# A change to a kernel

A Trainium2 kernel in raw Bass. Each change is traced through the code before it is run; then its result is given, and at the end why.

## The inputs

From the reference program:

~~~python
D_MODEL = 1024
BATCH = 1
SEQ = 512
DEPTH = 2
PLE_DIM = 256
GRID_W = 64
Q_BLOCK = 128
ROPE_THETA = 10000.0
EPS = 1e-6
HEAD_DIM = 64
GQA_Q_HEADS = 4
GQA_KV_HEADS = 2
MLA_HEADS = 4
MLA_Q_RANK = 256
MLA_KV_RANK = 128
MLA_NOPE_DIM = 64
MLA_ROPE_DIM = 32
MLA_V_DIM = 64
S5_WIDTH = D_MODEL // 2
S5_GROUP_CH = 16
S5_GROUPS = S5_WIDTH // S5_GROUP_CH
S5_STATE = 64
GQA_WIDTH = GQA_Q_HEADS * HEAD_DIM
MLA_WIDTH = MLA_HEADS * MLA_V_DIM
MIX_WIDTH = GQA_WIDTH + MLA_WIDTH + S5_WIDTH
IN_WIDTHS = (GQA_Q_HEADS * HEAD_DIM, GQA_KV_HEADS * HEAD_DIM, GQA_KV_HEADS * HEAD_DIM,
             MLA_Q_RANK, MLA_KV_RANK, MLA_ROPE_DIM, S5_WIDTH)
IN_COLS = sum(IN_WIDTHS)
SPLIT_POINTS = tuple(sum(IN_WIDTHS[:k]) for k in range(1, len(IN_WIDTHS)))
N_KEYS = 128
N_EXPERTS = N_KEYS * N_KEYS
PEER_HEADS = 8
PEER_QUERY_DIM = 256
PEER_HALF = PEER_QUERY_DIM // 2
PEER_TOPK = 16
PEER_CHUNK = 128
kernel_name = 'hybrid_gqa_mla_s5_peer_encoder'
~~~

The reference program's inputs, by name, type and shape:

~~~text
x: float32 [1, 512, 1024]
p: float32 [2, 1, 512, 256]
mix_norm: float32 [2, 1024]
w_in: float32 [2, 1024, 1440]
gqa_q_norm: float32 [2, 64]
gqa_k_norm: float32 [2, 64]
mla_q_norm: float32 [2, 256]
w_mla_q_up: float32 [2, 256, 384]
mla_kv_norm: float32 [2, 128]
w_mla_kv_up: float32 [2, 128, 512]
s5_a_re: float32 [2, 2, 32, 64]
s5_a_im: float32 [2, 2, 32, 64]
s5_log_dt: float32 [2, 2, 32]
s5_b_re: float32 [2, 2, 32, 64, 16]
s5_b_im: float32 [2, 2, 32, 64, 16]
s5_c_re: float32 [2, 2, 32, 16, 64]
s5_c_im: float32 [2, 2, 32, 16, 64]
s5_d: float32 [2, 512]
w_glu: float32 [2, 512, 512]
b_glu: float32 [2, 512]
group_out_norm: float32 [2, 1024]
w_out: float32 [2, 1024, 1024]
ffn_norm: float32 [2, 1024]
w_peer_query: float32 [2, 1024, 2048]
peer_sub_keys: float32 [2, 2, 128, 128]
peer_down: float32 [2, 16384, 1024]
peer_up: float32 [2, 16384, 1024]
ple_norm: float32 [2, 1024]
w_ple_gate: float32 [2, 1024, 1024]
w_ple_proj: float32 [2, 256, 1024]
final_norm: float32 [1024]
~~~

## The kernel

This version passes the check below. Parts that the changes do not touch are left out, as marked.

~~~python
from contextlib import ExitStack
import numpy as np
import concourse.bass as bass
from concourse import mybir
F32 = mybir.dt.float32
BF16 = mybir.dt.bfloat16
U32 = mybir.dt.uint32
ALU = mybir.AluOpType
ACT = mybir.ActivationFunctionType
AX = mybir.AxisListType
P = 128
LAYERS = 2
T = 512
TT = T // P
D = 1024
DT = D // P
EPS = 1e-6
HD = 64
ROPE = 32
MD = HD + ROPE
G, CH, ST = 32, 16, 64
Q = 8
NK = T // Q
MT = G * CH // P
GM = G // MT
KEYS = 128
HEADS, TOPK = 8, 16
BLOCKS = 4
JB = KEYS // BLOCKS
BATCH = 8
BY_ACT = 4
MIX, GQ, GK, MQ, MKV, GROUP, FFN, PLE, FIN, BGLU, NVEC = 0, 8, 9, 10, 12, 13, 21, 29, 37, 45, 49
T_QA, T_KA, T_QL, T_KVL, T_U, T_VA = 0, 2, 3, 5, 6, 10
N_IN = 11
MAGIC = 12582912.0
TWO_PI = (6.28125, 0.0019350051879882812, 3.019916050561733e-07)
PI_SAFE = 3.1415925
class Phase:
    def __init__(self, nc, *names):
        self.nc, self.names = nc, names
    def __enter__(self):
        self.stack = ExitStack()
        self.sems = [self.stack.enter_context(self.nc.semaphore(n)) for n in self.names]
        return self
    def sb(self, name, shape, dt=F32):
        return self.stack.enter_context(self.nc.sbuf_tensor(name, shape, dt))
    def psum(self, name, shape):
        return self.stack.enter_context(self.nc.psum_tensor(name, shape, F32))
    def __exit__(self, *exc):
        if exc[0] is None:
            nc = self.nc
            nc.all_engine_barrier()
            for s in self.sems:
                nc.gpsimd.sem_clear(s)
            nc.all_engine_barrier()
        return self.stack.__exit__(*exc)
def linear(nc, name, tiles, k, width, weight, products, act_step=None, dve_step=None, banks=1):
    ring = 3
    with Phase(nc, *[f"{name}_weight{r}" for r in range(ring)], f"{name}_product", f"{name}_act",
# ... lines 60 to 64 left out
        with nc.Block() as block:
            @block.sync
            def _(sp):
                for i in range(tiles):
                    if i >= ring:
                        sp.wait_ge(s_product, i - ring + 1)
                    sp.dma_start(w[:, i % ring], weight(i)).then_inc(s_weight[i % ring], 16)
            @block.tensor
            def _(pe):
                for i in range(tiles):
                    pe.wait_ge(s_weight[i % ring], 16 * (i // ring + 1))
                    if i >= 2:
                        pe.wait_ge(s_free, i - 1)
                    products(i, ps[:, i % 2], w[:, i % ring]).then_inc(s_product, 1)
            @block.scalar
            def _(act):
                for i in range(tiles if act_step else 0):
                    act.wait_ge(s_product, i + 1)
                    if dve_step and i >= 2:
                        act.wait_ge(s_dve, i - 1)
                    act_step(act, i, ps[:, i % 2]).then_inc(s_act, 1)
            @block.vector
            def _(dve):
                for i in range(tiles if dve_step else 0):
                    if act_step:
                        dve.wait_ge(s_act, i + 1)
                    else:
                        dve.wait_ge(s_product, i + 1)
                    dve_step(dve, i, ps[:, i % 2]).then_inc(s_dve, 1)
# ... lines 94 to 104 left out
            def _(act):
                for i, (src, mean, _, _, _) in enumerate(groups):
                    if i:
                        act.wait_ge(s_sum, i)
                        act.wait_ge(s_out, i)
                    for j, tile in enumerate(src):
                        nc.scalar.activation(sq[:, j], tile, ACT.Square).then_inc(s_square, 1)
                    act.wait_ge(s_sum, i + 1)
                    nc.scalar.activation(root[:], ps[:, i % 2], ACT.Sqrt, bias=K.eps[:, 0:1],
                                         scale=1.0 / mean).then_inc(s_root, 1)
            @block.tensor
            def _(pe):
                for i, (src, _, ones, _, _) in enumerate(groups):
                    for j in range(len(src)):
                        pe.wait_ge(s_square, first[i] + j + 1)
                        last = nc.tensor.matmul(ps[:, i % 2], ones[:], sq[:, j], start=(j == 0),
                                                stop=(j == len(src) - 1))
                    last.then_inc(s_sum, 1)
            @block.vector
            def _(dve):
                for i, (src, _, _, gain, dst) in enumerate(groups):
                    dve.wait_ge(s_root, i + 1)
                    nc.vector.reciprocal(inv[:], root[:])
                    dve.drain()
                    for j, tile in enumerate(src):
                        last = nc.vector.scalar_tensor_tensor(
                            out=dst[j], in0=tile, scalar=K.vec[:, gain + j:gain + j + 1], in1=inv[:],
                            op0=ALU.mult, op1=ALU.mult)
                    last.then_inc(s_out, 1)
                    dve.drain()
# ... lines 135 to 139 left out
            def _(sp):
                sp.dma_start(K.h[:], x_t).then_inc(s_load, 16)
                sp.dma_start(K.const[:], const).then_inc(s_load, 16)
                sp.wait_ge(s_load, 32)
            @block.gpsimd
            def _(pool):
                nc.gpsimd.memset(K.ones[:], 1.0).then_inc(s_fill, 1)
                nc.gpsimd.memset(K.eps[:], EPS).then_inc(s_fill, 1)
def in_projection(nc, K, A, l, w_in, w_rope):
    def products(i, ps, w):
        if i < T_VA:
            for k in range(DT):
                last = nc.tensor.matmul(ps[:, 0], w[:, k], K.xn[:, k], start=(k == 0), stop=(k == DT - 1))
            return last
        for tt in range(TT):
            for k in range(DT):
                last = nc.tensor.matmul(ps[:, 0, tt * P:(tt + 1) * P], K.xn[:, k, tt * P:(tt + 1) * P],
                                        w[:, k], start=(k == 0), stop=(k == DT - 1))
        return last
    def out(act, i, ps):
        if T_U <= i < T_VA:
            return nc.scalar.copy(A.up[:, i - T_U].rearrange("p (q k) -> p q k", q=Q),
                                  ps[:, 0].rearrange("p (k q) -> p q k", q=Q))
        dst = (A.va[:].rearrange("p a b -> p (a b)") if i == T_VA else A.kvl[:] if i == T_KVL
               else A.ql[:, i - T_QL] if i >= T_QL else A.qka[:, i])
        return nc.scalar.copy(dst, ps[:, 0])
    linear(nc, "inproj", N_IN, DT, P, lambda i: w_in[l, i], products, act_step=out)
    def rope_products(i, ps, w):
        for k in range(DT):
            last = nc.tensor.matmul(ps[HD:MD, 0], w[:, k], K.xn[:, k], start=(k == 0), stop=(k == DT - 1))
        return last
    linear(nc, "inrope", 1, DT, ROPE, lambda i: w_rope[l], rope_products,
           act_step=lambda act, i, ps: nc.scalar.copy(A.kpe[HD:MD, :], ps[HD:MD, 0]))
def regroup(nc, name, scratch, chans, places, back):
    by_chan = scratch.rearrange("(m p) q k -> p m (q k)", p=P)
    by_place = scratch.rearrange("(g c) q k -> q c g k", c=CH)
    with Phase(nc, f"{name}_stored", f"{name}_loaded") as ph:
        s_stored, s_loaded = ph.sems
        with nc.Block() as block:
            @block.sync
            def _(sp):
                if not back:
                    sp.dma_start(by_chan, chans[:]).then_inc(s_stored, 16)
                    sp.wait_ge(s_stored, 16)
# ... lines 184 to 192 left out
def cmul(eng, out_r, out_i, a, b, tmp_r, tmp_i):
    eng.tensor_tensor(out_r, a[0], b[0], ALU.mult)
    eng.tensor_tensor(tmp_r, a[1], b[1], ALU.mult)
    eng.tensor_tensor(out_i, a[0], b[1], ALU.mult)
    eng.tensor_tensor(tmp_i, a[1], b[0], ALU.mult)
    eng.drain()
    eng.tensor_tensor(out_r, out_r, tmp_r, ALU.subtract)
    return eng.tensor_tensor(out_i, out_i, tmp_i, ALU.add)
def s5_tables(nc, S, l, s5_lam):
    H = ST
# ... lines 203 to 210 left out
            def _(sp):
                sp.dma_start(lam[:], s5_lam[l]).then_inc(s_load, 16)
            @block.scalar
            def _(act):
                act.wait_ge(s_load, 16)
                nc.scalar.activation(t[:, 0], lam[:, 2], ACT.Exp).then_inc(s_act, 1)
                act.wait_ge(s_dve, 1)
                nc.scalar.activation(t[:, 3], t[:, 1], ACT.Exp).then_inc(s_act, 1)
                act.wait_ge(s_dve, 2)
                nc.scalar.activation(t[:, 6], t[:, 4], ACT.Sin).then_inc(s_act, 1)
                nc.scalar.activation(t[:, 7], t[:, 5], ACT.Sin).then_inc(s_act, 1)
# ... lines 222 to 300 left out
            def _(sp):
                sp.dma_start(bc[:], s5_bc[l, m]).then_inc(s_load, 16)
                sp.dma_start(dd[:], s5_d[l, m]).then_inc(s_load, 16)
                sp.wait_ge(s_full, 1)
                for q in range(Q):
                    sp.dma_start(S.m0[q * CH:(q + 1) * CH, bass.ds(m * GM, GM), :],
                                 full[:, :, Q - 1 - q:2 * Q - 1 - q].rearrange("c g t d -> c g (t d)")
                                 ).then_inc(s_m0, 16)
                sp.wait_ge(s_m0, 16 * Q)
# ... lines 310 to 415 left out
            def _(act):
                act.wait_ge(s_done, 1)
                for r in range(2):
                    nc.scalar.copy(S.xq[ST:P, r], S.x[ST:P, :, r].rearrange("p k g -> p g k")[:, :, ::-1])
# ... lines 420 to 425 left out
            def _(pe):
                for m in range(MT):
                    if m >= 2:
                        pe.wait_ge(s_gelu, m - 1)
                    for gg in range(GM):
                        g = m * GM + gg
                        nc.tensor.matmul(ps[:, m % 2, gg], S.m0[:, g], S.ug[:, g], start=True, stop=False)
                        for r in range(2):
                            last = nc.tensor.matmul(ps[:, m % 2, gg],
                                                    S.qmap[:, r, g, 1:Q + 1].rearrange("p s c -> p (s c)"),
                                                    S.xq[:, r, g], start=False, stop=(r == 1))
                    last.then_inc(s_y, 1)
            @block.scalar
            def _(act):
                for m in range(MT):
                    act.wait_ge(s_y, m + 1)
                    nc.scalar.activation(z[:, m * GM:(m + 1) * GM], ps[:, m % 2],
                                         ACT.Gelu_apprx_tanh).then_inc(s_gelu, 1)
def s5_glu(nc, K, A, l, w_glu):
    with nc.sbuf_tensor("sig", [P, 2, T], F32) as sig:
        def products(i, ps, w):
            for k in range(MT):
                last = nc.tensor.matmul(ps[:, 0], w[:, k], A.up[:, k], start=(k == 0), stop=(k == MT - 1))
            return last
        def gate(act, i, ps):
            return nc.scalar.activation(sig[:, i % 2], ps[:, 0], ACT.Sigmoid, bias=K.vec[:, BGLU + i:BGLU + i + 1])
        def out(dve, i, ps):
            return nc.vector.tensor_tensor(
                A.mixed[:, 4 + i].rearrange("p (k q) -> p q k", q=Q),
                A.up[:, i].rearrange("p (q k) -> p q k", q=Q),
                sig[:, i % 2].rearrange("p (q k) -> p q k", q=Q), ALU.mult)
# ... lines 457 to 465 left out
            def _(sp):
                sp.dma_start(table[:], rope_a).then_inc(s_load, 16)
            @block.tensor
            def _(pe):
                for i in range(3):
                    nc.tensor.matmul(ps[:, i], K.turn_a[:], A.qka[:, i], start=True, stop=True).then_inc(s_turn, 1)
            @block.vector
            def _(dve):
                v = nc.vector
                dve.wait_ge(s_load, 16)
                for i in range(3):
                    dve.wait_ge(s_turn, i + 1)
                    v.tensor_tensor(t[:, 0], ps[:, i], table[:, 1], ALU.mult)
                    v.tensor_tensor(t[:, 1], A.qka[:, i], table[:, 0], ALU.mult)
                    dve.drain()
                    v.tensor_tensor(A.qka[:, i], t[:, 0], t[:, 1], ALU.add).then_inc(s_out, 1)
                    dve.drain()
# ... lines 483 to 495 left out
            def _(sp):
                sp.dma_start(wq[:], w_qup[l]).then_inc(s_load, 16)
                sp.dma_start(wkv[:], w_kvup[l]).then_inc(s_load, 16)
                sp.dma_start(table[rot], rope_b).then_inc(s_load, 16)
# ... lines 500 to 523 left out
            def _(act):
                for h in range(4):
                    act.wait_ge(s_q, h + 1)
                    nc.scalar.copy(A.qb[0:MD, h], ps_a[0:MD, h % 2]).then_inc(s_qout, 1)
                for h in range(4):
                    act.wait_ge(s_k, h + 1)
                    nc.scalar.copy(A.kb[0:HD, h], ps_a[0:HD, h % 2]).then_inc(s_kout, 1)
                act.wait_ge(s_v, 1)
                nc.scalar.copy(A.vb[:].rearrange("p a b -> p (a b)"),
                               ps_v[:].rearrange("p a b -> p (a b)")).then_inc(s_vout, 1)
# ... lines 534 to 548 left out
def attention(nc, K, A):
# ... lines 550 to 558 left out
    N = len(heads) * TT
    with Phase(nc, "att_score", "att_max", "att_exp", "att_norm", "att_turn", "att_turned", "att_value",
# ... lines 561 to 568 left out
        with nc.Block() as block:
            @block.tensor
            def _(pe):
                def turn(n):
                    pe.wait_ge(s_norm, n + 1)
                    if n >= 2:
                        pe.wait_ge(s_turned, n - 1)
                    for kt in range(TT):
                        last = nc.tensor.transpose(ps_t[:, n % 2, kt], w[:, n % 2, kt * P:(kt + 1) * P], K.ident[:])
                    last.then_inc(s_turn, 1)
                def values(h):
                    lo = (h % 2) * HD
                    pe.wait_ge(s_turned, TT * (h + 1))
                    if h >= 2:
                        pe.wait_ge(s_out, h - 1)
                    for kt in range(TT):
                        last = nc.tensor.matmul(ps_o[lo:lo + HD, h % 2], heads[h][2][kt], wt[:, h % 2, kt],
                                                start=(kt == 0), stop=(kt == TT - 1))
                    last.then_inc(s_value, 1)
                for n in range(N + 2):
# ... lines 589 to 594 left out
                    if n >= 2:
                        turn(n - 2)
                    if n >= 6 and (n - 6) % TT == 0:
                        values((n - 6) // TT)
                values(len(heads) - 1)
# ... lines 600 to 617 left out
            def _(act):
                def turned(n):
                    h, qt = divmod(n, TT)
                    act.wait_ge(s_turn, n + 1)
                    if h >= 2:
                        act.wait_ge(s_value, h - 1)
                    nc.scalar.copy(wt[:, h % 2, :, qt * P:(qt + 1) * P], ps_t[:, n % 2]).then_inc(s_turned, 1)
                def out(h):
                    lo = (h % 2) * HD
                    act.wait_ge(s_value, h + 1)
                    nc.scalar.copy(A.mixed[lo:lo + HD, h // 2], ps_o[lo:lo + HD, h % 2]).then_inc(s_out, 1)
                for n in range(N + 2):
# ... lines 630 to 636 left out
                    if n >= 2:
                        turned(n - 2)
                    if n >= 7 and (n - 7) % TT == 0:
                        out((n - 7) // TT)
                for h in range((N + 1 - 7) // TT + 1, len(heads)):
                    out(h)
def mix_out(nc, K, A, l, w_out):
    def products(i, ps, w):
        for k in range(DT):
            last = nc.tensor.matmul(ps[:, 0], w[:, k], A.mixed[:, k], start=(k == 0), stop=(k == DT - 1))
        return last
    linear(nc, "mixout", DT, DT, P, lambda i: w_out[l, i], products,
           dve_step=lambda dve, i, ps: nc.vector.tensor_tensor(K.h[:, i], K.h[:, i], ps[:, 0], ALU.add))
# ... lines 650 to 657 left out
            def _(sp):
                sp.dma_start(emb[:], p_t[l]).then_inc(s_load, 16)
                sp.wait_ge(s_load, 16)
        def products(i, ps, w):
            for k in range(DT):
                nc.tensor.matmul(ps[:, 0], w[:, k], K.xn[:, k], start=(k == 0), stop=(k == DT - 1))
            for k in range(2):
                last = nc.tensor.matmul(ps[:, 1], w[:, DT + k], emb[:, k], start=(k == 0), stop=(k == 1))
            return last
        def out(dve, i, ps):
            nc.vector.tensor_tensor(t[:, i % 2], gate[:, i % 2], ps[:, 1], ALU.mult)
            dve.drain()
            return nc.vector.tensor_tensor(K.h[:, i], K.h[:, i], t[:, i % 2], ALU.add)
# ... lines 671 to 673 left out
def peer(nc, K, l, w_query, sub_keys, down_t, up):
    GB = 2 * BATCH
    STEPS = 4
    TURNS = JB // STEPS
    VB = DT // 2
    names = (["w_query0", "w_query1", "sub_keys"] + [f"down{r}" for r in range(2)] + [f"up{r}" for r in range(STEPS)]
             + ["hidden", "gelu", "query", "query_out", "scores", "scores_out", "ranked", "shifted", "exped",
                "picked", "pick_turn", "pick_turned", "hot_i", "hot_j", "gate", "gated", "value", "added"])
    with Phase(nc, *["peer_" + n for n in names]) as ph:
        S = dict(zip(names, ph.sems))
        s_wq = [S["w_query0"], S["w_query1"]]
        s_down = [S[f"down{r}"] for r in range(2)]
        s_up = [S[f"up{r}"] for r in range(STEPS)]
        act_w = ph.sb("act_w", [P, JB, T])
        down_w = ph.sb("down_w", [P, 2, DT, P])
        up_w = ph.sb("up_w", [P, STEPS, VB * P])
        dist = ph.sb("dist", [P, 2, BY_ACT, KEYS], BF16)
        hot_i = ph.sb("hot_i", [P, 2, BATCH, KEYS])
        hot_j = ph.sb("hot_j", [P, 2, BATCH, JB])
        pick_a = ph.sb("pick_a", [P, 4 * BATCH])
        pick_v = ph.sb("pick_v", [P, 3, 4 * BATCH])
        pick_t = ph.sb("pick_t", [P, 3, T])
        ps_v = ph.psum("ps_val", [P, VB, T])
        ps_a = ph.psum("ps_hid", [P, 2, T])
        ps_g = ph.psum("ps_gate", [P, 2, GB, JB])
        other = ph.sb("act_o", [P, JB, T])
        room = [other[:].rearrange("p j t -> p (j t)"), 0]
        def carve(shape, dt=F32):
            n = int(np.prod(shape)) // (2 if dt == BF16 else 1)
            v = room[0][:, room[1]:room[1] + n]
            room[1] += n
            v = v if dt == F32 else v.bitcast(dt)
            names = "abcd"[:len(shape)]
            sizes = {c: s for c, s in zip(names[1:], shape[1:])}
            return v.rearrange(f"p ({' '.join(names)}) -> p {' '.join(names)}", **sizes) if len(shape) > 1 else v
        wq = carve([2, DT, 256])
        keys = carve([2, KEYS])
        qh = carve([2, 2, T])
        sc = [carve([TT * 2, KEYS]) for _ in range(2)]
        top = carve([TT * 2, TOPK])
        topi = carve([TT * 2, TOPK], U32)
        cand = carve([TT, TOPK * TOPK])
        best = carve([TT, TOPK])
        besti = carve([TT, TOPK], U32)
        rank = carve([2, TT, TOPK], U32)
        rankb = carve([2, TT, TOPK], BF16)
        keyb = carve([TT * 2, TOPK], BF16)
        eq = carve([TT, TOPK, TOPK], BF16)
        picks = carve([3, TT, P])
        sums = carve([TT, HEADS])
        assert room[1] <= JB * T
        wbuf = [act_w, other]
        with nc.Block() as block:
            @block.sync
            def _(sp):
                def down(q, j, n):
                    sp.dma_start(down_w[:, j % 2], down_t[l, bass.ds(q * JB + n, 1)].rearrange("o p k i -> p (o k) i")
                                 ).then_inc(s_down[j % 2], 16)
                def load_up(q, half, j, u):
                    sp.dma_start(up_w[:, u], up[l, bass.ds(q * JB + j, 1), half].rearrange("o p d -> p (o d)")
                                 ).then_inc(s_up[u], 16)
                def down_turn(q, it):
                    for u in range(STEPS):
                        n = it * STEPS + u
                        if not (isinstance(n, int) and q == 0 and n < 2):
                            sp.wait_ge(S["hidden"], q * JB + n - 1)
                        down(q, u, n)
                def up_turn(q, half, it):
                    base = (2 * q + half) * JB
                    for u in range(STEPS):
                        n = it * STEPS + u
                        if not (isinstance(n, int) and base == 0 and n < STEPS):
                            sp.wait_ge(S["value"], base + n - STEPS + 1)
                        load_up(q, half, n, u)
                def down_block(q):
                    down_turn(q, 0)
                    with sp.Fori(1, TURNS) as it:
                        down_turn(q, it)
                def up_block(q):
                    for half in range(2):
                        up_turn(q, half, 0)
                        with sp.Fori(1, TURNS) as it:
                            up_turn(q, half, it)
                down_block(0)
                for q in range(BLOCKS):
                    if q + 1 < BLOCKS:
                        down_block(q + 1)
                    up_block(q)
            @block.tensor
            def _(pe):
                def hidden(q, n, u):
                    pe.wait_ge(s_down[u % 2], 16 * ((q * JB + n - (u % 2)) // 2 + 1) if isinstance(n, int)
                               else 8 * q * JB + 8 * (n - (u % 2)) + 16)
                    if not (isinstance(n, int) and q * JB + n < 2):
                        pe.wait_ge(S["gelu"], q * JB + n - 1)
                    for k in range(DT):
                        last = nc.tensor.matmul(ps_a[:, u % 2], down_w[:, u % 2, k], K.xn[:, k], start=(k == 0),
                                                stop=(k == DT - 1))
                    last.then_inc(S["hidden"], 1)
                def value(q, half, n, u, first):
                    base = (2 * q + half) * JB
                    pe.wait_ge(s_up[u], (16 * ((base + n) // STEPS + 1)) if isinstance(n, int)
                               else 16 * (base // STEPS + 1) + 4 * (n - u))
                    for c in range(VB):
                        if first and 2 * q + half:
                            pe.wait_ge(S["added"], VB * (2 * q + half - 1) + c + 1)
                        rhs = wbuf[q % 2][:, bass.ds(n, 1)].rearrange("p o t -> p (o t)")
                        last = nc.tensor.matmul(ps_v[:, c], up_w[:, u, c * P:(c + 1) * P], rhs,
                                                start=first, stop=False, skip_group_check=True)
                    last.then_inc(S["value"], 1)
                def head(it, u):
                    h = it * 2 + u
                    first = isinstance(h, int) and h == 0
                    pe.wait_ge(s_wq[u], 16 * (it + 1))
                    for c in range(2):
                        if not first:
                            pe.wait_ge(S["query_out"], 2 * h - 1 + c)
                        for k in range(DT):
                            last = nc.tensor.matmul(ps_v[:, c], wq[:, u, k, c * P:(c + 1) * P], K.xn[:, k],
                                                    start=(k == 0), stop=(k == DT - 1))
                        last.then_inc(S["query"], 1)
                    pe.wait_ge(S["query_out"], 2 * h + 2)
                    if not first:
                        pe.wait_ge(S["scores_out"], h)
                    for tt in range(TT):
                        for c in range(2):
                            lo = (tt % 2) * 256 + c * P
                            last = nc.tensor.matmul(ps_v[:, 2 + tt // 2, lo:lo + P], qh[:, u, c, tt * P:(tt + 1) * P],
                                                    keys[:, c], start=True, stop=True)
                    last.then_inc(S["scores"], 1)
                def gates(q, quad, u):
                    if u % 2 == 0 and not (isinstance(quad, int) and q == 0 and quad == 0):
                        pe.wait_ge(S["gated"], q * (T // GB) + quad * 2 + u // 2 - 1)
                    pe.wait_ge(S["hot_i"], q * (T // BATCH) + quad * 4 + u + 1)
                    pe.wait_ge(S["hot_j"], q * (T // BATCH) + quad * 4 + u + 1)
                    for i in range(BATCH):
                        last = nc.tensor.matmul(ps_g[:, u // 2, (u % 2) * BATCH + i], hot_i[:, u % 2, i],
                                                hot_j[:, u % 2, i], start=True, stop=True)
                    last.then_inc(S["gate"], 1)
                def head_turn(it):
                    for u in range(2):
                        head(it, u)
                        for s in range(4):
                            hidden(0, it * 8 + u * 4 + s, s)
                pe.wait_ge(S["sub_keys"], 16)
                head_turn(0)
                with pe.Fori(1, HEADS // 2) as it:
                    head_turn(it)
                pe.wait_ge(S["picked"], 1)
                for n in range(3):
                    for tt in range(TT):
                        last = nc.tensor.transpose(ps_v[:, n, tt * P:(tt + 1) * P], picks[:, n, tt], K.ident[:])
                    last.then_inc(S["pick_turn"], 1)
                def loop(turn):
                    turn(0)
                    with pe.Fori(1, TURNS) as it:
                        turn(it)
                def second_block(it):
                    for u in range(STEPS):
                        hidden(1, it * STEPS + u, u)
                        for s in range(2):
                            gates(0, it * 2 + u // 2, (u % 2) * 2 + s)
                def value_turn(q, half, it):
                    for u in range(STEPS):
                        value(q, half, it * STEPS + u, u, isinstance(it, int) and u == 0)
                        if q + 1 < BLOCKS:
                            gates(q + 1, half * TURNS + it, u)
                def hidden_turn(q, it):
                    for u in range(STEPS):
                        hidden(q, it * STEPS + u, u)
                loop(second_block)
                pe.wait_ge(S["pick_turned"], 3)
                for q in range(BLOCKS):
                    pe.wait_ge(S["gated"], (q + 1) * (T // GB))
                    for half in range(2):
                        loop(lambda it: value_turn(q, half, it))
                    if q + 2 < BLOCKS:
                        loop(lambda it: hidden_turn(q + 2, it))
            @block.scalar
            def _(act):
                def gelu(q, n, u):
                    act.wait_ge(S["hidden"], q * JB + n + 1)
                    dst = wbuf[q % 2][:, bass.ds(n, 1)].rearrange("p o t -> p (o t)")
                    nc.scalar.activation(dst, ps_a[:, u % 2], ACT.Gelu_apprx_tanh).then_inc(S["gelu"], 1)
                def load_query(h, u):
                    act.dma_start(wq[:, u], w_query[l, bass.ds(h, 1)].rearrange("o p k c -> p (o k) c")
                                  ).then_inc(s_wq[u], 16)
                def first(it):
                    return isinstance(it, int) and it == 0
                def head(it, u, load):
                    h = it * 2 + u
                    for c in range(2):
                        act.wait_ge(S["query"], 2 * h + c + 1)
                        if not first(it):
                            act.wait_ge(S["scores"], h - 1)
                        nc.scalar.copy(qh[:, u, c], ps_v[:, c]).then_inc(S["query_out"], 1)
                    act.wait_ge(S["scores"], h + 1)
                    if load:
                        load_query(h + 2, u)
                    if not first(it):
                        act.wait_ge(S["ranked"], h - 1)
                    nc.scalar.copy(sc[u].rearrange("p a b -> p (a b)"),
                                   ps_v[:, 2:4].rearrange("p a b -> p (a b)")).then_inc(S["scores_out"], 1)
                def head_turn(it, load=True):
                    for u in range(2):
                        head(it, u, load)
                        for s in range(4):
                            gelu(0, it * 8 + u * 4 + s, s)
                act.dma_start(keys, sub_keys[l]).then_inc(S["sub_keys"], 16)
                for u in range(2):
                    load_query(u, u)
                head_turn(0)
                with act.Fori(1, HEADS // 2 - 1) as it:
                    head_turn(it)
                head_turn(HEADS // 2 - 1, load=False)
                act.wait_ge(S["shifted"], 1)
                nc.scalar.activation(picks[:, 2], picks[:, 2], ACT.Exp).then_inc(S["exped"], 1)
                for n in range(3):
                    act.wait_ge(S["pick_turn"], n + 1)
                    nc.scalar.mul(pick_t[:, n], ps_v[:, n], -1.0 if n == 0 else 1.0).then_inc(S["pick_turned"], 1)
                act.drain()
                def onehots(q, quad, u):
                    if u == 0:
                        nc.scalar.copy(pick_a[:], pick_t[:, 0, bass.ds(quad * 4 * BATCH, 4 * BATCH)])
                        act.drain()
                    if not (isinstance(quad, int) and q == 0 and quad == 0 and u < 2):
                        act.wait_ge(S["gate"], q * (T // BATCH) + quad * 4 + u - 1)
                    for i in range(BY_ACT):
                        t = u * BATCH + i
                        nc.scalar.activation(dist[:, u % 2, i], K.iota[:], ACT.Abs, bias=pick_a[:, t:t + 1])
                    act.drain()
                    nc.scalar.activation(hot_i[:, u % 2, 0:BY_ACT], dist[:, u % 2], ACT.Relu, bias=1.0,
                                         scale=-1.0).then_inc(S["hot_i"], 1)
                def second_block(it):
                    for u in range(STEPS):
                        gelu(1, it * STEPS + u, u)
                        for s in range(2):
                            onehots(0, it * 2 + u // 2, (u % 2) * 2 + s)
                second_block(0)
                with act.Fori(1, TURNS) as it:
                    second_block(it)
                for q in range(BLOCKS - 1):
                    with act.Fori(0, 2 * TURNS) as quad:
                        for u in range(4):
                            onehots(q + 1, quad, u)
                    if q + 2 < BLOCKS:
                        with act.Fori(0, TURNS) as it:
                            for u in range(STEPS):
                                gelu(q + 2, it * STEPS + u, u)
            @block.vector
            def _(dve):
                v = nc.vector
                NEG = -3.0e38
                def top16(values, out, index, rows):
                    for i in range(rows):
                        v.max(out[:, i, 0:8], values[:, i])
                    dve.drain()
                    for i in range(rows):
                        v.max_index(index[:, i, 0:8], out[:, i, 0:8], values[:, i])
                    for i in range(rows):
                        v.match_replace(values[:, i], out[:, i, 0:8], values[:, i], NEG)
                    dve.drain()
                    for i in range(rows):
                        v.max(out[:, i, 8:16], values[:, i])
                    dve.drain()
                    for i in range(rows):
                        v.max_index(index[:, i, 8:16], out[:, i, 8:16], values[:, i])
                    dve.drain()
                def head(it, u):
                    h = it * 2 + u
                    cols = bass.ds(h * TOPK, TOPK)
                    dve.wait_ge(S["scores_out"], h + 1)
                    v.tensor_copy(sums[:, 0, 0:1], sc[u][:, 0, 0:1])
                    top16(sc[u], top, topi, TT * 2)
                    v.tensor_copy(keyb, topi)
                    pair = top.rearrange("p (t c) k -> p t c k", c=2)
                    shape = [P, TT, TOPK, TOPK]
                    v.tensor_tensor(cand.rearrange("p t (a b) -> p t a b", b=TOPK),
                                    pair[:, :, 0].unsqueeze(3).broadcast_to(shape),
                                    pair[:, :, 1].unsqueeze(2).broadcast_to(shape), ALU.add)
                    dve.drain()
                    top16(cand, best, besti, TT)
                    v.tensor_scalar(rank[:, 0], besti, 4, None, ALU.logical_shift_right)
                    v.tensor_scalar(rank[:, 1], besti, 15, None, ALU.bitwise_and)
                    v.tensor_tensor(picks[:, 2, :, cols], best,
                                    best[:, :, 0:1].broadcast_to([P, TT, TOPK]), ALU.subtract)
                    dve.drain()
                    v.tensor_copy(rankb, rank)
                    dve.drain()
                    keypair = keyb.rearrange("p (t c) k -> p t c k", c=2)
                    iota16 = K.iotab[:, 0:TOPK].unsqueeze(1).unsqueeze(1).broadcast_to(shape)
                    for c in range(2):
                        v.tensor_tensor(eq, rankb[:, c].unsqueeze(3).broadcast_to(shape), iota16, ALU.is_equal)
                        dve.drain()
                        v.tensor_tensor(eq, eq, keypair[:, :, c].unsqueeze(2).broadcast_to(shape), ALU.mult)
                        dve.drain()
                        last = v.tensor_reduce(picks[:, c, :, cols], eq, AX.X, ALU.add)
                        dve.drain()
                    dve.sem_inc(S["ranked"], 1)
                v.tensor_copy(K.iotab[:], K.iota[:])
                dve.drain()
                for u in range(2):
                    head(0, u)
                with dve.Fori(1, HEADS // 2) as it:
                    for u in range(2):
                        head(it, u)
                dve.drain().then_inc(S["shifted"], 1)
                dve.wait_ge(S["exped"], 1)
                weights = picks[:, 2].rearrange("p t (h k) -> p t h k", k=TOPK)
                v.tensor_reduce(sums, weights, AX.X, ALU.add)
                dve.drain()
                v.reciprocal(sums, sums)
                dve.drain()
                v.tensor_tensor(weights, weights, sums.unsqueeze(3).broadcast_to([P, TT, HEADS, TOPK]),
                                ALU.mult).then_inc(S["picked"], 1)
                dve.wait_ge(S["pick_turned"], 3)
                def gate_quad(q, quad):
                    v.tensor_copy(pick_v[:], pick_t[:, :, bass.ds(quad * 4 * BATCH, 4 * BATCH)])
                    dve.drain()
                    for u in range(4):
                        if not (isinstance(quad, int) and q == 0 and quad == 0 and u < 2):
                            dve.wait_ge(S["gate"], q * (T // BATCH) + quad * 4 + u - 1)
                        for i in range(BATCH):
                            t = u * BATCH + i
                            last = v.tensor_scalar(hot_j[:, u % 2, i], K.iota[:, q * JB:(q + 1) * JB],
                                                   pick_v[:, 1, t:t + 1], pick_v[:, 2, t:t + 1], ALU.is_equal,
                                                   ALU.mult)
                            if i >= BY_ACT:
                                last = v.tensor_scalar(hot_i[:, u % 2, i], K.iota[:], pick_v[:, 0, t:t + 1], 0.0,
                                                       ALU.add,
                                                       ALU.is_equal)
                        last.then_inc(S["hot_j"], 1)
                        if u == 2:
                            apply(q, quad, 0)
                    apply(q, quad, 1)
                def apply(q, quad, bank):
                    dve.wait_ge(S["gate"], q * (T // BATCH) + quad * 4 + bank * 2 + 2)
                    w = wbuf[q % 2][:, :, bass.ds(quad * 2 * GB + bank * GB, GB)]
                    v.tensor_tensor(w, w, ps_g[:, bank].rearrange("p t j -> p j t"),
                                    ALU.mult).then_inc(S["gated"], 1)
                def gate_quads(q, a, b):
                    if a == 0:
                        dve.wait_ge(S["gelu"], JB * (q + 1))
                        gate_quad(q, 0)
                    with dve.Fori(max(a, 1), b) as quad:
                        gate_quad(q, quad)
                def add(q, half):
                    dve.wait_ge(S["value"], (2 * q + half + 1) * JB)
                    for c in range(VB):
                        n = half * VB + c
                        v.tensor_tensor(K.h[:, n], K.h[:, n], ps_v[:, c], ALU.add).then_inc(S["added"], 1)
                gate_quads(0, 0, 2 * TURNS)
                for q in range(BLOCKS):
                    for half in range(2):
                        if q + 1 < BLOCKS:
                            gate_quads(q + 1, half * TURNS, (half + 1) * TURNS)
                        add(q, half)
class Views:
    pass
def encoder(nc, x_t, const, vec, w_in, w_rope, rope_a, rope_b, w_qup, w_kvup, s5_lam, s5_bc, s5_d, w_glu, w_out,
            w_query, sub_keys, down_t, up, p_t, w_ple, scratch, out):
    with ExitStack() as ctx:
        def sb(name, shape, dt=F32):
            return ctx.enter_context(nc.sbuf_tensor(name, shape, dt))
        K = Views()
        K.h = sb("h", [P, DT, T])
        K.xn = sb("xn", [P, DT, T])
        K.const = sb("const", [P, 5, P])
        K.ident, K.pairs, K.turn_a, K.iota = (K.const[:, n] for n in range(4))
        K.turn_b = K.const[:, 4, 0:ROPE]
        K.iotab = sb("iotab", [P, P], BF16)
        K.ones = sb("ones", [P, P])
        K.eps = sb("eps", [P, 1])
        K.vec = sb("vec", [P, NVEC])
        constants(nc, K, x_t, const)
        with nc.Fori(0, LAYERS) as l:
            with Phase(nc, "vec_load") as ph:
                s_load, = ph.sems
                with nc.Block() as block:
                    @block.sync
                    def _(sp):
                        sp.dma_start(K.vec[:], vec[l]).then_inc(s_load, 16)
                        sp.wait_ge(s_load, 16)
            def tiles(t, a, b):
                return [t[:, n] for n in range(a, b)]
            rmsnorm(nc, K, "mixn", [(tiles(K.h, 0, DT), D, K.ones, MIX, tiles(K.xn, 0, DT))])
            with ExitStack() as layer:
                def lb(name, shape):
                    return layer.enter_context(nc.sbuf_tensor(name, shape, F32))
                A = Views()
                A.mixed = lb("mixed", [P, DT, T])
                A.qka = lb("qka", [P, 3, T])
                A.va = lb("va", [P, TT, P])
                A.ql = lb("ql", [P, 2, T])
                A.kvl = lb("kvl", [P, T])
                A.kpe = lb("kpe", [P, T])
                A.up = lb("up_cols", [P, MT, T])
                in_projection(nc, K, A, l, w_in, w_rope)
                with ExitStack() as ssm:
                    def mb(name, shape):
                        return ssm.enter_context(nc.sbuf_tensor(name, shape, F32))
                    S = Views()
                    S.ug = mb("ug", [P, G, NK])
                    S.qmap = mb("qmap", [P, 2, G, Q + 2, CH])
                    S.m0 = mb("m0", [P, G, Q * CH])
                    S.s = mb("s5_s", [P, NK, 2, G])
                    S.factor = mb("factor", [P, 2, G])
                    S.outpow = mb("outpow", [P, 3, Q + 2, G])
                    S.inpow = mb("inpow", [P, 2, Q, G])
                    S.step = mb("step", [P, 2, 2, G])
                    regroup(nc, "uin", scratch, A.up, S.ug, False)
                    s5_tables(nc, S, l, s5_lam)
                    with nc.Fori(0, MT) as m:
                        s5_maps(nc, K, S, l, m, s5_bc, s5_d)
                    with nc.sbuf_tensor("s5_xq", [P, 2, G, NK], F32) as xq:
                        S.xq = xq
                        with nc.sbuf_tensor("s5_x", [P, NK, 2, G], F32) as x:
                            S.x = x
                            s5_scan(nc, S)
                        with nc.sbuf_tensor("s5_z", [P, G, NK], F32) as z:
                            s5_output(nc, S, z)
                            regroup(nc, "zout", scratch, A.up, z, True)
                s5_glu(nc, K, A, l, w_glu)
                rmsnorm(nc, K, "latn", [
                    (tiles(A.qka, 0, 1), HD, K.pairs, GQ, tiles(A.qka, 0, 1)),
                    (tiles(A.qka, 1, 2), HD, K.pairs, GQ, tiles(A.qka, 1, 2)),
                    (tiles(A.qka, 2, 3), HD, K.pairs, GK, tiles(A.qka, 2, 3)),
                    (tiles(A.ql, 0, 2), 2 * P, K.ones, MQ, tiles(A.ql, 0, 2)),
                    ([A.kvl[:]], P, K.ones, MKV, [A.kvl[:]])])
                gqa_rope(nc, K, A, rope_a)
                with nc.sbuf_tensor("qb", [P, 4, T], F32) as qb, nc.sbuf_tensor("kb", [P, 4, T], F32) as kb, \
                        nc.sbuf_tensor("vb", [P, TT, 4 * HD], F32) as vb:
                    A.qb, A.kb, A.vb = qb, kb, vb
                    mla_heads(nc, K, A, l, w_qup, w_kvup, rope_b)
                    attention(nc, K, A)
                rmsnorm(nc, K, "groupn", [(tiles(A.mixed, a, b), (b - a) * P, K.ones, GROUP + a, tiles(A.mixed, a, b))
                                          for a, b in ((0, 2), (2, 4), (4, 8))])
                mix_out(nc, K, A, l, w_out)
            rmsnorm(nc, K, "ffnn", [(tiles(K.h, 0, DT), D, K.ones, FFN, tiles(K.xn, 0, DT))])
            peer(nc, K, l, w_query, sub_keys, down_t, up)
            rmsnorm(nc, K, "plen", [(tiles(K.h, 0, DT), D, K.ones, PLE, tiles(K.xn, 0, DT))])
            ple(nc, K, l, p_t, w_ple)
        rmsnorm(nc, K, "finn", [([K.h[:, n] for n in range(DT)], D, K.ones, FIN, [K.xn[:, n] for n in range(DT)])])
        with Phase(nc, "out_store") as ph:
            s_store, = ph.sems
            with nc.Block() as block:
                @block.sync
                def _(sp):
                    sp.dma_start(out, K.xn[:]).then_inc(s_store, 16)
                    sp.wait_ge(s_store, 16)
def rope_table(n, dim):
    half = dim // 2
    t = np.arange(n)
    freqs = (np.float32(10000.0) ** (-np.arange(0, half, 2, dtype=np.float32) / np.float32(half))).astype(np.float32)
    r, c = (t // 64).astype(np.float32), (t % 64).astype(np.float32)
    ang = np.concatenate([r[:, None] * freqs, c[:, None] * freqs], axis=-1).astype(np.float32)
    return np.cos(ang).T, np.sin(ang).T
def shape_constants():
    const = np.zeros((P, 5, P), np.float32)
    const[:, 0] = np.eye(P)
    const[:, 1] = np.kron(np.eye(2), np.ones((HD, HD)))
    const[:, 3] = np.arange(P)
    def turn(dim):
        m = np.zeros((dim, dim), np.float32)
        h = dim // 2
        m[np.arange(h) + h, np.arange(h)] = -1.0
        m[np.arange(h), np.arange(h) + h] = 1.0
        return m
    const[:, 2] = np.kron(np.eye(2), turn(HD))
    const[HD:MD, 4, 0:ROPE] = turn(ROPE)
    ca, sa = rope_table(T, HD)
    cb, sb = rope_table(T, ROPE)
    rope_a = np.stack([np.tile(ca, (4, 1)), np.tile(sa, (4, 1))], 1).astype(np.float32)
    rope_b = np.stack([np.tile(cb, (2, 1)), np.tile(sb, (2, 1))], 1).astype(np.float32)
    return const, np.ascontiguousarray(rope_a), np.ascontiguousarray(rope_b)
def lay_out(i):
    L = LAYERS
    c = np.ascontiguousarray
    const, rope_a, rope_b = shape_constants()
    def cols(a, n):
        return np.asarray(a).reshape(L, n, P).transpose(0, 2, 1)
    def tiled(a, rows, width=P):
        return a.reshape(L, rows, P, -1, width).transpose(0, 3, 2, 1, 4)
    vec = np.concatenate([
        cols(i["mix_norm"], DT), cols(np.tile(i["gqa_q_norm"], (1, 2)), 1), cols(np.tile(i["gqa_k_norm"], (1, 2)), 1),
        cols(i["mla_q_norm"], 2), cols(i["mla_kv_norm"], 1), cols(i["group_out_norm"], DT), cols(i["ffn_norm"], DT),
        cols(i["ple_norm"], DT), cols(np.tile(i["final_norm"], (L, 1)), DT), cols(i["b_glu"], MT)], axis=2)
    w = i["w_in"]
    qa, ka, va, ql, kvl, kr, u = np.split(w, np.cumsum([256, 128, 128, 256, 128, 32]), axis=2)
    qa = qa.reshape(L, D, 2, 2, HD).transpose(0, 1, 3, 2, 4).reshape(L, D, 256)
    w_in = tiled(np.concatenate([qa, ka, ql, kvl, u, va], axis=2), DT)
    w_rope = tiled(kr, DT, ROPE)[:, 0]
    w_qup = i["w_mla_q_up"].reshape(L, 2, P, 4 * MD).transpose(0, 2, 1, 3)
    w_kvup = i["w_mla_kv_up"].reshape(L, P, 4, 2, HD)
    def states(a):
        return a.transpose(0, 1, 3, 2).reshape(L, P, G)
    ldt = np.broadcast_to(i["s5_log_dt"][:, :, :, None], (L, 2, G, ST))
    s5_lam = np.stack([states(i["s5_a_re"]), states(i["s5_a_im"]), states(ldt)], axis=2)
    b = [i[n].transpose(0, 1, 3, 2, 4).reshape(L, P, MT, GM, CH) for n in ("s5_b_re", "s5_b_im")]
    cc = [i[n].transpose(0, 1, 4, 2, 3).reshape(L, P, MT, GM, CH) for n in ("s5_c_re", "s5_c_im")]
    s5_bc = np.stack(b + cc, axis=2).transpose(0, 3, 1, 2, 4, 5)
    s5_d = i["s5_d"].reshape(L, MT, GM, CH).transpose(0, 1, 3, 2)
    w_query = tiled(i["w_peer_query"], DT, 256)
    sub_keys = i["peer_sub_keys"].transpose(0, 3, 1, 2)
    down_t = i["peer_down"].reshape(L, KEYS, KEYS, DT, P).transpose(0, 2, 4, 3, 1)
    up = i["peer_up"].reshape(L, KEYS, KEYS, 2, D // 2).transpose(0, 2, 3, 1, 4)
    w_ple = np.concatenate([tiled(i["w_ple_gate"], DT), tiled(i["w_ple_proj"], 2)], axis=3)
    return [c(a) for a in (
        i["x"][0].reshape(T, DT, P).transpose(2, 1, 0), const, vec, w_in, w_rope, rope_a, rope_b, w_qup, w_kvup,
        s5_lam, s5_bc, s5_d, tiled(i["w_glu"], MT), tiled(i["w_out"], DT), w_query, sub_keys, down_t, up,
        i["p"][:, 0].reshape(L, T, 2, P).transpose(0, 3, 2, 1), w_ple)]
_NAMES = ["x_t", "const", "vec", "w_in", "w_rope", "rope_a", "rope_b", "w_qup", "w_kvup", "s5_lam", "s5_bc", "s5_d",
          "w_glu", "w_out", "w_query", "sub_keys", "down_t", "up", "p_t", "w_ple"]
def kernel(**inputs):
    import concourse.bacc as _bacc
    from concourse import mybir as _mybir
    from concourse.bass_utils import run_bass_kernel_spmd as _run
    nc = _bacc.Bacc("TRN2", target_bir_lowering=False, num_devices=1)
    arrays, args = {}, []
    for name, a in zip(_NAMES, lay_out({k: np.asarray(v) for k, v in inputs.items()})):
        arrays[f"in_{name}"] = a
        args.append(nc.dram_tensor(f"in_{name}", a.shape, _mybir.dt.from_np(a.dtype), kind="ExternalInput").ap())
    scratch = nc.dram_tensor("s5_scratch", (G * CH, Q, NK), F32, kind="Internal").ap()
    out = nc.dram_tensor("out_0_dram", (P, DT, T), F32, kind="ExternalOutput").ap()
    encoder(nc, *args, scratch, out)
    r = _run(nc, [arrays], core_ids=[0])
    got = r.results[0]["out_0_dram"]
    return np.ascontiguousarray(got.transpose(2, 1, 0).reshape(1, T, D))
~~~

## The check

Each version is built for the chip and then run in the instruction-level simulator with its race detector on. The run must end, and the outputs must be finite and agree with the reference within bounds. A version can fail by a data race, a semaphore race, a deadlock, NaN or inf, wrong values, a read of memory that it has not written, or a refusal by the build. The simulator fills memory that was never written with NaN and refuses most reads of bytes that still belong to an earlier tile.

## Change 1, to the kernel above

~~~diff
--- before.py
+++ after.py
@@ -894,6 +894,7 @@
                 act.drain()
                 def onehots(q, quad, u):
                     if u == 0:
+                        act.drain()
                         nc.scalar.copy(pick_a[:], pick_t[:, 0, bass.ds(quad * 4 * BATCH, 4 * BATCH)])
                         act.drain()
                     if not (isinstance(quad, int) and q == 0 and quad == 0 and u < 2):
@@ -906,9 +907,9 @@
                                          scale=-1.0).then_inc(S["hot_i"], 1)
                 def second_block(it):
                     for u in range(STEPS):
-                        gelu(1, it * STEPS + u, u)
                         for s in range(2):
                             onehots(0, it * 2 + u // 2, (u % 2) * 2 + s)
+                        gelu(1, it * STEPS + u, u)
                 second_block(0)
                 with act.Fori(1, TURNS) as it:
                     second_block(it)
@@ -988,6 +989,7 @@
                                 ALU.mult).then_inc(S["picked"], 1)
                 dve.wait_ge(S["pick_turned"], 3)
                 def gate_quad(q, quad):
+                    dve.drain()
                     v.tensor_copy(pick_v[:], pick_t[:, :, bass.ds(quad * 4 * BATCH, 4 * BATCH)])
                     dve.drain()
                     for u in range(4):
@@ -1003,9 +1005,10 @@
                                                        ALU.add,
                                                        ALU.is_equal)
                         last.then_inc(S["hot_j"], 1)
+                        if u == 0 and not (isinstance(quad, int) and quad == 0):
+                            apply(q, quad - 1, 1)
                         if u == 2:
                             apply(q, quad, 0)
-                    apply(q, quad, 1)
                 def apply(q, quad, bank):
                     dve.wait_ge(S["gate"], q * (T // BATCH) + quad * 4 + bank * 2 + 2)
                     w = wbuf[q % 2][:, :, bass.ds(quad * 2 * GB + bank * GB, GB)]
@@ -1017,6 +1020,8 @@
                         gate_quad(q, 0)
                     with dve.Fori(max(a, 1), b) as quad:
                         gate_quad(q, quad)
+                    if b == 2 * TURNS:
+                        apply(q, b - 1, 1)
                 def add(q, half):
                     dve.wait_ge(S["value"], (2 * q + half + 1) * JB)
                     for c in range(VB):
~~~

### Trace

1. The hunks in diff order.
   - ACT `onehots`: a drain before the `pick_a` copy.
   - ACT `second_block`: `gelu(1, ...)` moves after its two `onehots`. It touches `ps_a`, `other`, and semaphores hidden, gelu, gate and hot_i.
   - DVE `gate_quad`: a drain before the `pick_v` copy.
   - DVE `gate_quad`: `apply(q, quad, 1)` leaves the end. `apply(q, quad - 1, 1)` runs after u == 0 of the next quad. It touches `ps_g[:, 1]`, `wbuf`, gate and gated.
   - `gate_quads`: `apply(q, 15, 1)` after the loop when b == 16.

2. `pick_a`. Readers are the Abs activations of u = 0..3. After them comes `act.drain()`, then Relu. The next copy now has its own drain in front and the old one behind. `dist[:, u % 2]` is read by the Relu of u-2, and the drain in `onehots` u-1 stands before the next Abs on that slot. Closed.

3. Can the new ACT order deadlock? Number gates of block 0 as k = 2n+s. PE runs hidden(1,n), gates(2n), gates(2n+1). ACT runs onehots(2n), onehots(2n+1), gelu(1,n).
   - n=0: onehots 0 and 1 need no gate; hidden(1,0) needs gelu >= 31, already met by block 0. gelu(1,0) waits hidden >= 33.
   - n=1: onehots 2 and 3 wait gate >= 1 and 2; hidden(1,1) needs gelu >= 32.
   - n=2: hidden(1,2) waits gelu >= 33, which is gelu(1,0), ahead of onehots 2 on ACT.
   - n=31: onehots 63 waits gate >= 62, from gates(61), which PE issues before hidden(1,31); hidden(1,31) needs gelu >= 62, that is gelu(1,29).
   Every wait points to earlier work, so no cycle arises here.

4. `gelu(1, ...)` writes `other`, where `picks` lives. ACT passed `act.wait_ge(S["pick_turn"], n + 1)` to 3 beforehand, so PE has read `picks`; DVE finished its carved reads before picked. The ps_a bank u % 2 is rewritten only after gelu n-2. Closed by those waits.

5. `pick_v`. The old trailing apply waited on gate 4*quad+4, which covered the u=3 reads of `pick_v`. That cover is removed. Does the copy now overwrite a running read? The added `dve.drain()` stands directly before it, and the later drain covers the copy to its readers.

6. The delayed apply, q = 0. DVE in quad 0: u=0, u=1, u=2 (gate >= 1), apply(0,0,0) at gate >= 2, u=3 (gate >= 2). Quad 1: u=0 waits gate >= 3, writes hot_j 5, then apply(0,0,1) waits 0+0+2+2 = 4. PE gates(0,0,3) needs hot_j >= 4, already given. gates(0,1,0) needs gated >= 1, apply(0,0,0); gates(0,1,2) needs gated >= 2, apply(0,0,1), which precedes DVE's u=2. Then apply(0,1,0) waits gate >= 6. At the last quad, gates(0,15,2) needs 30 applies: quads 0..14, both banks. The closing apply(0,15,1) waits gate >= 64 and makes gated 32, which PE awaits before values.

7. PSUM. apply(quad-1,1) reads `ps_g[:, 1]`, a 16*32 fp32 bank of 2 KiB. PE may at that time write bank 0 for gates(quad,0). It next writes bank 1 in gates(quad,2), under gated >= q*32 + 2*quad, whose 2*quad-th increment of the block is exactly that apply. The Trainium skill forbids two engines in one bank and quadrant at once; the wait keeps them apart.

8. The split into halves, q+1 = 1. Half 0 covers quads 0..7 and leaves apply(1,7,1) pending while DVE enters add(0,0), waiting value >= 32. PE's quad 7 needs at u=2 gated >= 32+14, met by quads 0..6. So all 32 values issue and add proceeds. Half 1: gates(1,8,0) needs 32+15, met by apply(1,7,0). DVE's loop starts at quad 8; after u=0, at gate >= 95 (64+32-1), it runs apply(1,7,1) at gate >= 96. Then gates(1,8,2) needs 48, the total just reached. b = 16 closes with apply(1,15,1) before add(0,1).

9. Do other accesses hit the pending columns? They lie in wbuf[(q+1)%2]; gelu(q+2) writes wbuf[q%2]. Values of q+1 wait gated >= 32*(q+2). No conflict.

10. Operands. Python quad 0 is skipped; loop values start at 1 or 8, so quad-1 >= 0. Columns run from 16 to 479 in loops and 496..511 at the end, inside T. `n - (u % 2)` times 8 already uses such register arithmetic. hot slots keep their gate waits: u=0 of a quad waits 4*quad-1, the gates(quad-1,2) that read slot 0.

11. Weighing: no fault stands. The riskiest access is the delayed read of `ps_g[:, 1]` against PE's next write, closed by `pe.wait_ge(S["gated"], ...)`; next is the `pick_v` overwrite, closed by the new drain. The forecast is a pass.

Verdict before the run: it passes the check (chance of passing: 91 in 100).

### Result

The version passed the check.

## Why change 1 passed

A near version failed with a data race:

~~~text
RaceCondition: Single-core race (core 0)
WRITE(pick_v) without proper synchronization with prior op READ(pick_v) which is DVE instruction #1205, but this WRITE is only synchronized with DVE instructions through #1204.
Prior Instruction I-7327 : DVE TensorScalarPtr wait:S[peer_gate]>=1 out=[dt.float32@hot_j_set:[[512, 128], [1, 32]]] in=[dt.float32@const_set+384:[[640, 128], [1, 32]], dt.float32@pick_v_set+48:[[96, 128], [1, 1]], dt.float32@pick_v_set+80:[[96, 128], [1, 1]]] op0=AluOpType.is_equal reverse0=False op1=AluOpType.mult reverse1=False apply_transpose=False is_tensor_scalar_addr=False is_scalar_tensor_tensor=False is_tensor_tensor_scan=False negate_second_output=False 
[cut]
~~~

From that version to this one:

~~~diff
--- before.py
+++ after.py
@@ -895,4 +895,5 @@
                 def onehots(q, quad, u):
                     if u == 0:
+                        act.drain()
                         nc.scalar.copy(pick_a[:], pick_t[:, 0, bass.ds(quad * 4 * BATCH, 4 * BATCH)])
                         act.drain()
@@ -989,4 +990,5 @@
                 dve.wait_ge(S["pick_turned"], 3)
                 def gate_quad(q, quad):
+                    dve.drain()
                     v.tensor_copy(pick_v[:], pick_t[:, :, bass.ds(quad * 4 * BATCH, 4 * BATCH)])
                     dve.drain()
~~~

The delayed `apply(q, quad - 1, 1)` was most likely to break the reuse of `pick_v`. Previously `apply(q, quad, 1)` closed each quad. For q = 0 it waited for gate 4*quad+4, and PE gives that only after hot_j 4*quad+4, so every `pick_v` read of the quad had ended before the next copy.

With that call moved behind u == 0 of the next quad, the last wait before the copy is gate >= 4*quad+2, which covers only u = 0 and 1. The new `dve.drain()` directly before `v.tensor_copy(pick_v[:], ...)` replaces the lost cover.

The near version lacks that drain. Its message names the read at `pick_v_set+48` and `+80`. Row 1 starts at 32 and row 2 at 64, so t = 16, meaning u = 2, i = 0, which agrees with `peer_gate>=1` in quad 0. "Only synchronized ... through #1204" fits gate >= 2, which reaches the end of u = 1.

The rule comes from the message: here the VectorE write of `pick_v` after the VectorE read of the same bytes needs a wait or drain. The Trainium skill measures a same-engine read-after-write without a semaphore as stale; it shows no such run for this write-after-read.

PSUM bank 1 stays safe through `pe.wait_ge(S["gated"], ...)` before `gates(quad, 2)`.

On a chip. No chip run of this version is shown, and a pass in the simulator leaves that open.

The trace in hindsight. The forecast was right. Step 5 decided it: the removed gate wait had covered `pick_v`, and the drain replaces it. It names only the u=3 reads; u=2 was also uncovered, and the message reports that one.

Recounted: gated 2*quad before `gates(quad, 2)`, gate >= 96 for `apply(1,7,1)`, gated 48 at quad 8 and 64 gates at the close all agree with the code.

The pass settles, for the simulator, the deadlock doubts of steps 3, 6 and 8 and the bank doubt of step 7. Step 2 closes `pick_a`, where the drain between the Abs reads and the Relu already orders the reads, so the added ACT drain looks redundant (not run without it alone).

To carry over. When a consumer that waits on another engine is moved past a buffer's next overwrite, list every same-engine read which that wait had covered, and check that a drain, or another wait that covers those reads, stands between them and the overwrite.
